# A change to a kernel

A Trainium2 kernel in raw Bass. Each change is traced through the code before it is run; then its result is given, and at the end why.

## The inputs

From the reference program:

~~~python
D_MODEL = 1024
BATCH = 1
SEQ = 256
DEPTH = 2
HEAD_DIM = 64
FOX_HEADS = 6
DIL_KV_HEADS = 4
DIL_PATTERNS = ((128, 1), (512, 4), (2048, 16))
DIL_Q_HEADS = DIL_KV_HEADS * len(DIL_PATTERNS)
MOBA_HEADS = 6
MOBA_BLOCK = 256
MOBA_TOPK = 3
Q_BLOCK = 128
ROPE_THETA = 500000.0
ROPE_DIM = HEAD_DIM // 4
N_BRANCH = 3
D_FF = -(-(8 * D_MODEL) // (3 * 256)) * 256
LN_EPS = 1e-5
DN_ALPHA = (2 * DEPTH) ** 0.25
DN_BETA = (8 * DEPTH) ** -0.25
IN_SIZES = (FOX_HEADS * HEAD_DIM, FOX_HEADS * HEAD_DIM, FOX_HEADS * HEAD_DIM, FOX_HEADS,
            DIL_Q_HEADS * HEAD_DIM, DIL_KV_HEADS * HEAD_DIM, DIL_KV_HEADS * HEAD_DIM,
            MOBA_HEADS * HEAD_DIM, MOBA_HEADS * HEAD_DIM, MOBA_HEADS * HEAD_DIM,
            N_BRANCH * D_MODEL)
D_IN = sum(IN_SIZES)
kernel_name = 'hybrid_fox_dilated_moba_deepnorm'
_drawn_inputs = setup_inputs
def setup_inputs(seed: int = 0) -> dict:
    key = jax.random.key(seed)
    ks = jax.random.split(key, 20)
    f32 = jnp.float32
    in_scales = (1.0, 1.0, DN_BETA, 0.1, 1.0, 1.0, DN_BETA, 1.0, 1.0, DN_BETA, 1.0)
    col_scale = jnp.concatenate([jnp.full((n,), sc, f32) for n, sc in zip(IN_SIZES, in_scales)])
    wa = FOX_HEADS * HEAD_DIM
    wb = DIL_KV_HEADS * HEAD_DIM
    wc = MOBA_HEADS * HEAD_DIM
    nrm = lambda k, shp: jax.random.normal(k, shp, f32)
    return {
        'x': nrm(ks[0], (BATCH, SEQ, D_MODEL)),
        'ln_in_g': 1.0 + 0.02 * nrm(ks[1], (D_MODEL,)),
        'ln_in_b': 0.02 * nrm(ks[2], (D_MODEL,)),
        'w_in': nrm(ks[3], (DEPTH, D_MODEL, D_IN)) * D_MODEL ** -0.5 * col_scale,
        'b_f': jax.random.uniform(ks[4], (DEPTH, FOX_HEADS), f32, 2.0, 6.0),
        'w_pa': nrm(ks[5], (DEPTH, wa, D_MODEL)) * wa ** -0.5,
        'w_pb': nrm(ks[6], (DEPTH, wb, D_MODEL)) * wb ** -0.5,
        'w_pc': nrm(ks[7], (DEPTH, wc, D_MODEL)) * wc ** -0.5,
        'w_o': nrm(ks[8], (DEPTH, D_MODEL, D_MODEL)) * D_MODEL ** -0.5 * DN_BETA,
        'ln1_g': 1.0 + 0.02 * nrm(ks[9], (DEPTH, D_MODEL)),
        'ln1_b': 0.02 * nrm(ks[10], (DEPTH, D_MODEL)),
        'w_gate': nrm(ks[11], (DEPTH, D_MODEL, D_FF)) * D_MODEL ** -0.5,
        'w_up': nrm(ks[12], (DEPTH, D_MODEL, D_FF)) * D_MODEL ** -0.5,
        'w_down': nrm(ks[13], (DEPTH, D_FF, D_MODEL)) * D_FF ** -0.5 * DN_BETA,
        'ln2_g': 1.0 + 0.02 * nrm(ks[14], (DEPTH, D_MODEL)),
        'ln2_b': 0.02 * nrm(ks[15], (DEPTH, D_MODEL)),
    }
def setup_inputs(seed=0):
    import zlib
    import numpy as np
    out = dict(_drawn_inputs(seed))
    spreads = {}
    factors = {'b_f': 32.824}
    for name, (base, spread) in spreads.items():
        noise = np.random.default_rng([zlib.crc32(name.encode()), seed]).standard_normal(out[name].shape)
        drawn = base * np.exp(spread * noise) if base else spread * noise
        out[name] = __import__('jax').numpy.asarray(drawn.astype(out[name].dtype))
    for name, factor in factors.items():
        out[name] = (out[name] * factor).astype(out[name].dtype)
    return out
~~~

## The kernel

This version passes the check below. Parts that the changes do not touch are left out, as marked.

~~~python
import math
from contextlib import ExitStack
import concourse.bass as bass
from concourse import mybir
F32 = mybir.dt.float32
F32R = mybir.dt.float32r
I32 = mybir.dt.int32
ALU = mybir.AluOpType
ACT = mybir.ActivationFunctionType
P = 128
D_MODEL, SEQ, DEPTH = 1024, 256, 2
HEAD_DIM, ROPE_HALF = 64, 8
ROPE_THETA = 500000.0
FOX_HEADS, DIL_KV_HEADS, MOBA_HEADS = 6, 4, 6
DIL_PATTERNS = ((128, 1), (512, 4), (2048, 16))
GROUPS = len(DIL_PATTERNS)
D_FF = 2816
LN_EPS = 1e-5
ALPHA = (2 * DEPTH) ** 0.25
SCALE = HEAD_DIM ** -0.5
TT = SEQ // P
KT = D_MODEL // P
NW = 512
D_IN = 6662
GATE0 = D_IN - 3 * D_MODEL
BIG = 1e30
TOP = 3e38
QKV = [
# ... lines 29 to 37 left out
BRANCH_KT = [3, 2, 3]
BRANCH_HEADS = [FOX_HEADS, DIL_KV_HEADS, MOBA_HEADS]
K_PAIR = [3, 6, 3]
HI_SLOTS, RAW_SLOTS = 5, 3
PAIRS = [h // 2 for h in BRANCH_HEADS]
HELD = 3
STAGES = 2
FFN_CHUNKS = D_FF // 256
def layer_pieces(layer, w):
    def rows(m, k0, nk, c0, width):
        return m[layer, k0 * P:(k0 + nk) * P, c0:c0 + width].rearrange("(k p) n -> p k n", p=P)
    out = {}
    order = []
    def piece(name, transfers, nk, cols):
        out[name] = (transfers, nk, cols)
        order.append(name)
    for c, (c0, width, _) in enumerate(QKV):
        for half in range(2):
            piece(("qkv", c, half), [(rows(w["w_in"], 4 * half, 4, c0, width), 0, width)], 4, width)
    for b, name in enumerate(("w_pa", "w_pb", "w_pc")):
        for n in range(2):
# ... lines 59 to 66 left out
    def gate_up(c):
        for half in range(2):
            piece(("gu", c, half), [(rows(w["w_gate"], 4 * half, 4, c * 256, 256), 0, 256),
                                    (rows(w["w_up"], 4 * half, 4, c * 256, 256), 256, 256)], 4, NW)
    def down(c):
        piece(("down", c), [(rows(w["w_down"], 2 * c, 2, 0, D_MODEL), 0, D_MODEL)], 2, D_MODEL)
# ... lines 73 to 83 left out
    def __init__(self):
        self.n = {}
    def next(self, key):
        self.n[key] = self.n.get(key, 0) + 1
        return self.n[key]
def write_plan(orders, base):
    plan = []
    count = Counts()
    aux = [0]
    gu_use = [0]
    def bank(b):
        return b, count.next(("bank", b))
    def aux_bank():
        aux[0] += 1
        return bank(6 + aux[0] % 2)
    def turn(src, buf, k0, nk, t, dst, dst_k0, ready):
        use = aux_bank()
        plan.append(("turn", src, buf, k0, nk, t, dst, dst_k0, use, ready, count.next("turn")))
        return use
    total = sum(len(o) for o in orders)
    split_next = [0]
    lo_waiting = []
    def split_hi():
        i = split_next[0]
        if i < total:
            plan.append(("hi", i, release.get(i - HI_SLOTS)))
            lo_waiting.append(i)
            split_next[0] += 1
    freed = [0]
    def split_lo():
        if lo_waiting:
            plan.append(("lo", lo_waiting.pop(0)))
    release = {}
    def mm(i, t, lhs, outs, frees, lhs_ready, full=()):
        while lo_waiting and lo_waiting[0] <= i:
            split_lo()
        split_lo()
        if freed[0]:
            freed[0] -= 1
            split_hi()
        plan.append(("mm", i, t, lhs, outs, frees and not full, lhs_ready, full))
        if frees:
            release[i] = ("filled", full[-1]) if full else ("used", count.next("used"))
            freed[0] += 1
    norm = [0]
    def statistics(srcs, times):
        plan.append(("statistics", list(srcs.items()), times))
    def scale(t):
        norm[0] += 1
        norm_n[t] = norm[0]
        plan.append(("scale", t, norm[0]))
    def split_to(i):
        while lo_waiting and lo_waiting[0] <= i:
            split_lo()
    A, B, C, D, E, F = 1, 3, 4, 3, 2, 2
    def second_norm(blocks, piece0):
        if blocks == A:
            split_to(piece0 + D)
            scale(1)
        if blocks == B:
            turn_x(1, 0)
        if blocks == C:
            turn_x(1, 1)
    turned = {}
    norm_n = {}
    def turn_x(t, *halves):
        for j in halves:
            turned[t, j] = turn("x", 0, 4 * j, 4, t, "act", 4 * j, ("x", 2 * (norm_n[t] - 1) + j + 1))
    statistics({t: None for t in range(TT)}, 1)
    scale(0)
    split_hi()
# ... lines 155 to 159 left out
    for _ in range(HI_SLOTS - 2):
# ... lines 161 to 163 left out
    for layer, order in enumerate(orders):
        at = {name: base[layer] + n for n, name in enumerate(order)}
        g0 = 3 * layer
        units = [(b, p, t) for b in range(3) for p in range(PAIRS[b]) for t in range(TT)]
        stage_of = {}
        tick_at = [0]
        def tick():
            k = tick_at[0]
            tick_at[0] += 1
            if 0 <= k - 1 < len(units) and stage_of[k - 1]["b"] == 1:
                plan.append(("sum", stage_of[k - 1]))
            if 0 <= k - 2 < len(units):
                d = stage_of[k - 2]
                d["pt"] = aux_bank()
                d["last"] = k - 2 == len(units) - 1
                plan.append(("turn_p", d))
            if k < len(units):
                b, p, t = units[k]
                u = layer * len(units) + k
                stage_of[k] = dict(b=b, p=p, t=t, s=[bank(4), bank(5)], u=u, w=(t + 1) * P,
                                   sum_n=count.next("sum") if b == 1 else 0, s2=None)
                stage_of[k]["qk"] = qk_last[b]
                plan.append(("scores", stage_of[k], g0 + b, layer))
        def half_tick():
            k = tick_at[0] - 1
            if 0 <= k < len(units) and stage_of[k]["b"] == 1 and stage_of[k]["t"]:
                stage_of[k]["s2"] = [bank(4), bank(5)]
                plan.append(("scores2", stage_of[k], g0 + 1))
            if 0 <= k - 2 < len(units):
                d = stage_of[k - 2]
                d["o"] = aux_bank()
                plan.append(("values", d, g0 + d["b"]))
                if d["p"] == PAIRS[d["b"]] - 1:
                    last_y[d["b"], d["t"]] = d["o"]
                    y_due.append((d["b"], d["t"]))
        y_due = []
        last_y = {}
        qk_last = {}
        y_turned = {}
        later = []
        mid = [False]
        def attend(ticks):
            due = y_due[:1]
            del y_due[:1]
            if ticks and mid[0]:
                half_tick()
                mid[0] = False
            elif ticks and tick_at[0] < len(units) + 2:
                tick()
                mid[0] = True
            for b, t in due:
                y_turned[b, t] = turn("y", 0, 0, BRANCH_KT[b], t, "y", 3 * ((g0 + b) % 2),
                                      ("bank", last_y[b, t]))
        def flush():
            todo, later[:] = list(later), []
            for f in todo:
                f()
        def qkv_done(c, t, use):
            segs = []
            col = 0
            for kind, b, first, width in QKV[c][2]:
                segs.append((kind, b, first, col, width))
                col += width
            ev = None
            for kind, b, first, col, width in segs:
                if kind == "qk":
                    staged[0] += 1
                    ev = dict(e=staged[0], b=b, pair=first, np=width // P, t=t, rope=b > 0, g=g0 + b, col=col)
            plan.append(("spread", layer, c, t, use, segs, ev, g0))
            if ev is not None:
                ev["rope_n"] = count.next("rope") if ev["rope"] else 0
                ev["use"] = use
                events.append(ev)
                ev["prev"] = events[-1 - STAGES] if len(events) > STAGES else None
                def turn_qk(ev=ev):
                    ev["bank"] = aux_bank()
                    qk_last[ev["b"]] = ev["bank"]
                    plan.append(("turn_qk", ev))
                later.append(turn_qk)
        def qkv(c, t, halves, use, frees, tick_too):
            for half in halves:
                mm(at[("qkv", c, half)], t, ("act", 4 * half), [(use, 0, QKV[c][1], half == 0, half == 1)],
                   frees, turned[t, half], (use,) if half else ())
                if tick_too and not (half == 1):
                    if c == 3 and t == TT - 1:
                        plan.append(("forget_sum", layer, aux_bank()))
                    attend(c > 3)
                    flush()
            if halves[-1] == 1:
                if tick_too:
                    attend(True)
                flush()
                qkv_done(c, t, use)
        for t in range(TT):
            for c in range(2):
                use0 = bank(2 * c + t)
                for half in range(2):
                    if t == 0 and layer:
                        second_norm(2 * c + half, at[("qkv", 0, 0)])
                    if t == 0 and layer == 0 and 2 * c + half == E:
                        turn_x(1, 0)
                    if t == 0 and layer == 0 and 2 * c + half == F:
                        turn_x(1, 1)
                    qkv(c, t, (half,), use0, t == TT - 1, False)
            if t == 0 and layer:
                second_norm(4, 0)
            if t == 0 and layer == 0 and 4 == E:
                turn_x(1, 0)
            if t == 0 and layer == 0 and 4 == F:
                turn_x(1, 1)
        for c in range(2, len(QKV)):
            use = [bank(2 * (c % 2) + t) for t in range(TT)]
            for half in range(2):
                for t in range(TT):
                    qkv(c, t, (half,), use[t], t == TT - 1, c > 2)
            if c == 2:
                plan.append(("forget", layer, use[TT - 1]))
        merged_done = {}
        def gates(b):
            for n in range(2):
                use = [bank(2 * n + t) for t in range(TT)]
                for half in range(2):
                    for t in range(TT):
                        mm(at[("gate", b, n, half)], t, ("act", 4 * half), [(use[t], 0, NW, half == 0, half == 1)],
                           t == TT - 1, turned[t, half], (use[t],) if half else ())
                        if half:
                            plan.append(("gate", n, t, use[t], merged_done.get((n, t)) if b == 2 else None))
                        attend(True)
                        flush()
        def turn_merged(n, t):
            turned["m", n, t] = turn("merged", 0, 4 * n, 4, t, "act", 4 * n, ("merge", merged_done[n, t]))
        def proj(b):
            for n in range(2):
                for t in range(TT):
                    use = bank(2 * n + t)
                    if (b, n, t) == (2, 1, 0):
                        turn_merged(0, 0)
                    mm(at[("proj", b, n)], t, ("y", 3 * ((g0 + b) % 2)), [(use, 0, NW, True, True)],
                       t == TT - 1, y_turned[b, t], (use,))
                    plan.append(("merge", b, n, t, use))
                    if b > 0:
                        merged_done[n, t] = count.next("merge")
                    attend(True)
            if b == 2:
                turn_merged(0, 1)
# ... lines 309 to 312 left out
        for t in range(TT):
            wo_use[t] = [bank(2 * n + t) for n in range(2)]
            for half in range(2):
                for n in range(2):
                    if t == 1 and half == 1 and n == 1:
                        turn_x(0, 0)
                    mm(at[("wo", half, n)], t, ("act", 4 * half), [(wo_use[t][n], 0, NW, half == 0, half == 1)],
                       t == TT - 1, turned["m", half, t], (wo_use[t][n],) if half else ())
                    if half == 0 and t == 0:
                        turn_merged(1, n)
            if t:
# ... lines 324 to 328 left out
        def gu_bank():
            gu_use[0] += 1
            return bank(4 + gu_use[0] % 2)
        def gate_up(c, t, half, use, frees):
            mm(at[("gu", c, half)], t, ("act", 4 * half), [(use, 0, NW, half == 0, half == 1)],
               frees, turned[t, half], (use,) if half else ())
            if half:
                hid[c, t] = use
                plan.append(("hidden", c, t, use, count.next("hid")))
        def turn_hid(c, t):
            turned["h", c, t] = turn("hid", c % 2, 0, 2, t, "y", 2 * (c % 3), ("bank", hid[c, t]))
        down_use = {t: None for t in range(TT)}
        def down(c, t, frees):
            if c == 0:
                down_use[t] = [bank(2 * n + t) for n in range(2)]
            last = c == FFN_CHUNKS - 1
            mm(at[("down", c)], t, ("y", 2 * (c % 3)),
               [(down_use[t][n], n * NW, NW, c == 0, last) for n in range(2)],
               frees, turned["h", c, t], tuple(down_use[t]) if last else ())
        for t in range(TT):
            for c in range(2):
                use = gu_bank()
                for half in range(2):
                    if t == 0:
                        second_norm(2 * c + half, at[("gu", 0, 0)])
                    gate_up(c, t, half, use, t == TT - 1)
                if t or c:
                    turn_hid(*((c - 1, t) if c else (1, t - 1)))
            if t == 0:
                second_norm(4, 0)
        down(0, 0, False)
        down(0, 1, True)
        turn_hid(1, 1)
        for c in range(2, FFN_CHUNKS):
# ... lines 363 to 374 left out
        for t in range(TT):
            for c in range(FFN_CHUNKS - HELD, FFN_CHUNKS):
                if t == 0 and c > last - TT:
                    turn_hid(last, c - last + TT - 1)
                if c == last and t == TT - 1 and layer < DEPTH - 1:
                    turn_x(0, 0)
                down(c, t, t == TT - 1)
            if t and layer < DEPTH - 1:
                turn_x(0, 1)
            statistics({t: down_use[t]}, 1)
            if t == 0 or layer == DEPTH - 1:
                scale(t)
    return plan
TABLE_COLS = P + SEQ + GROUPS * SEQ + 2 * TT * ROPE_HALF
def norm_params(d, j):
    if j == 0:
        return d["ln_in_g"], d["ln_in_b"]
    layer, second = (j - 1) // 2, (j - 1) % 2
    name = "ln2" if second else "ln1"
    return d[name + "_g"][layer], d[name + "_b"][layer]
def trunk(nc, d):
    orders, pieces, base = [], [], []
    for layer in range(DEPTH):
        order, table = layer_pieces(layer, d)
        base.append(len(pieces))
        orders.append(order)
        pieces += [table[name] for name in order]
    PLAN = write_plan(orders, base)
    with ExitStack() as ctx:
        def sb(name, shape, dtype=F32):
            return ctx.enter_context(nc.sbuf_tensor(name, shape, dtype))
        def sem(name):
            return ctx.enter_context(nc.semaphore(name))
        bank = [ctx.enter_context(nc.psum_tensor(f"bank{b}", [P, 512], F32)) for b in range(8)]
# ... lines 409 to 414 left out
        lo = {n: sb(n + "_lo", [P, k, SEQ], F32R) for n, k in
              (("act", KT), ("y", 6))}
        values = [sb(f"values{s}", [P, TT, 384]) for s in range(2)]
        qk_hi = [sb(f"qk_hi{s}", [P, 8, SEQ], F32R) for s in range(2)]
        qk_lo = [sb(f"qk_lo{s}", [P, 8, SEQ], F32R) for s in range(2)]
# ... lines 420 to 451 left out
        col = 0
        def table(width):
            nonlocal col
            col += width
            return tables[:, col - width:col]
        ident = table(P)
        upper, pick_table = merged[0][:, 0:SEQ], merged[0][:, SEQ:SEQ + FOX_HEADS]
# ... lines 459 to 462 left out
        raw_full = [sem(f"raw_full{s}") for s in range(RAW_SLOTS)]
        filled = [sem(f"filled{b}") for b in range(8)]
        drained = [sem(f"drained{b}") for b in range(8)]
        hi_done = sem("hi_done")
# ... lines 467 to 492 left out
        for i, (transfers, _, _) in enumerate(pieces):
            so_far[i % RAW_SLOTS] += 16 * len(transfers)
            raw_count.append(so_far[i % RAW_SLOTS])
        def weights(ring, i, n_rows):
            _, nk, cols = pieces[i]
            return ring[i % n_rows][:, 0:nk * cols]
        def source(src, buf, k, t):
            if src == "x":
                return x[t][:, k * P:(k + 1) * P]
            if src == "y":
                return y[:, t, k * P:(k + 1) * P]
            if src == "merged":
                return merged[t][:, k * P:(k + 1) * P]
            return act_fn[2 * buf + t][:, 256 + k * P:256 + (k + 1) * P]
        def group_view(ap, groups, width):
            return ap[:, 0:groups * width].rearrange("p (g k) -> p g k", g=groups)
        block = ctx.enter_context(nc.Block())
        @block.sync
        def _(sp):
            def load_gain_bias(j):
                g, b = norm_params(d, j)
                if j % 2:
                    b_pt, n_pt = last_probs
                    sp.wait_ge(filled[b_pt], n_pt)
                elif j:
                    sp.wait_ge(x_ready, 2 * TT * j)
                sp.dma_start(gain_bias[:, 0, :], g.partition_broadcast(P)).then_inc(gb_loaded, 16)
                sp.dma_start(gain_bias[:, 1, :], b.partition_broadcast(P)).then_inc(gb_loaded, 16)
            last_probs = None
            for t in range(TT):
                sp.dma_start(x[t][:, :], d["x"][t * P:(t + 1) * P, :]).then_inc(x_loaded[t], 16)
            sp.dma_start(tables[:, 0:P], d["tables"][:, 0:P]).then_inc(ident_loaded, 16)
            load_gain_bias(0)
            norms, put_off = 0, None
            for step in PLAN:
                if step[0] == "hi":
# ... lines 529 to 532 left out
                    dst = weights(raw, i, RAW_SLOTS).rearrange("p (k n) -> p k n", k=nk)
                    for src, c0, width in transfers:
                        sp.dma_start(dst[:, :, c0:c0 + width], src).then_inc(raw_full[i % RAW_SLOTS], 16)
                    if put_off is not None:
                        put_off -= 1
                        if put_off == 0:
                            load_gain_bias(norms // TT)
                            put_off = None
                    if i == 2:
                        sp.dma_start(tables[:, P:], d["tables"][:, P:TABLE_COLS]).then_inc(tables_loaded, 16)
# ... lines 543 to 547 left out
                elif step[0] == "scale":
                    norms += 1
                    if norms % TT == 0 and (norms // TT) % 2 == 0 and norms // TT <= 2 * DEPTH:
                        put_off = RAW_SLOTS
                elif step[0] == "turn_p" and step[1]["last"]:
                    last_probs = step[1]["pt"]
                    put_off = RAW_SLOTS
# ... lines 555 to 561 left out
        def _(pool):
            own = 0
            def link(ins):
                nonlocal own
                own += 1
                ins.then_inc(pool_own, 1)
                pool.wait_ge(pool_own, own)
# ... lines 569 to 571 left out
            for step in PLAN:
                if step[0] == "spread" and step[6] is not None and step[6]["rope"]:
                    ev = step[6]
                    b, n = ev["use"]
                    heads = 2 * ev["np"]
                    t = ev["t"]
                    v = stage[ev["e"] % STAGES][:, 0:heads * HEAD_DIM].rearrange(
                        "p (h d) -> p h d", d=HEAD_DIM)[:, :, 0:2 * ROPE_HALF].rearrange(
                        "p h (a i) -> p h a i", a=2)
                    c4 = cos[:, t, :].unsqueeze(1).unsqueeze(1).broadcast_to([P, heads, 2, ROPE_HALF])
                    s4 = sin[:, t, :].unsqueeze(1).unsqueeze(1).broadcast_to([P, heads, 2, ROPE_HALF])
                    rc, rs = rope_cos[:, 0:heads], rope_sin[:, 0:heads]
                    pool.wait_ge(drained[b], n)
                    link(pool.tensor_tensor(rc, v, c4, ALU.mult))
                    link(pool.tensor_tensor(rs, v, s4, ALU.mult))
                    link(pool.tensor_tensor(v[:, :, 0, :], rc[:, :, 0, :], rs[:, :, 1, :], ALU.subtract))
                    pool.tensor_tensor(v[:, :, 1, :], rc[:, :, 1, :], rs[:, :, 0, :], ALU.add).then_inc(roped, 1)
                    pool.wait_ge(roped, ev["rope_n"])
                elif step[0] == "sum":
                    u = step[1]
                    w, pr = u["w"], both_probs[u["t"]]
                    pool.wait_ge(exp_done, 2 * u["u"] + 2)
                    link(pool.tensor_tensor(pr[:, :, 0:w], pr[:, :, 0:w], pr[:, :, w:2 * w], ALU.add))
                    pool.tensor_tensor(pr[:, :, 0:w], pr[:, :, 0:w], pr[:, :, 2 * w:3 * w],
                                       ALU.add).then_inc(summed, 1)
        @block.scalar
        def _(act):
            own = 0
            def link(ins):
                nonlocal own
                own += 1
                ins.then_inc(act_own, 1)
                act.wait_ge(act_own, own)
            for step in PLAN:
                kind = step[0]
                if kind == "hi":
                    i = step[1]
                    act.wait_ge(raw_full[i % RAW_SLOTS], raw_count[i])
                    if i >= HI_SLOTS:
                        how, r = step[2]
                        if how == "filled":
                            act.wait_ge(filled[r[0]], r[1])
                        else:
                            act.wait_ge(piece_used, r)
                    act.copy(weights(w_hi, i, HI_SLOTS), weights(raw, i, RAW_SLOTS)).then_inc(hi_done, 1)
                elif kind == "turn":
                    _, src, buf, k0, nk, t, dst, dk, (b, n), _, idx = step
                    act.wait_ge(filled[b], n)
                    act.copy(hi[dst][:, dk:dk + nk, t * P:(t + 1) * P],
                             group_view(bank[b], nk, P)).then_inc(turn_hi, 1)
                elif kind == "spread":
                    _, layer, c, t, (b, n), segs, ev, g0 = step
                    act.wait_ge(filled[b], n)
                    for s, (what, br, first, col0, width) in enumerate(segs):
                        src = bank[b][:, col0:col0 + width]
                        if what == "qk":
                            if ev["prev"] is not None:
                                pb_, pn = ev["prev"]["bank"]
                                act.wait_ge(filled[pb_], pn)
                            out = stage[ev["e"] % STAGES][:, 0:width]
                        elif what == "v":
                            out = values[(g0 + br) % 2][:, t, first:first + width]
                        else:
                            out = f_in[:, t, :]
                        ins = act.copy(out, src)
                    ins.then_inc(drained[b], 1)
                elif kind == "turn_qk":
                    ev = step[1]
                    b, n = ev["bank"]
                    act.wait_ge(filled[b], n)
                    act.copy(qk_hi[ev["g"] % 2][:, ev["pair"]:ev["pair"] + ev["np"], ev["t"] * P:(ev["t"] + 1) * P],
                             group_view(bank[b], ev["np"], P)).then_inc(qk_hi_done, 1)
                elif kind == "forget_sum":
                    _, layer, (b, n) = step
                    act.wait_ge(filled[b], n)
                    act.copy(cum_row[:, :], bank[b][:, 0:SEQ]).then_inc(cum_hi_done, 1)
                elif kind == "forget":
                    _, layer, _ = step
                    act.wait_ge(neg_abs_ready, layer + 1)
                    link(act.activation(f_exp[:, :, :], f_neg_abs[:, :, :], ACT.Exp))
                    act.activation(f_exp[:, :, :], f_exp[:, :, :], ACT.Ln, bias=1.0).then_inc(log_ready, 1)
                    if layer == 0:
                        act.wait_ge(tables_loaded, 48)
                        act.copy(upper_r[:, :], upper)
                        act.copy(pick[:, :], pick_table)
                        act.wait_ge(logf_zeroed, 2)
                    act.wait_ge(logf_ready, layer + 1)
                    act.copy(logf_hi[:, :, :].rearrange("p t (q c) -> p t q c", q=4)[:, :, :, 0:FOX_HEADS],
                             neg_logf[:, :, :].unsqueeze(2).broadcast_to([P, TT, 4, FOX_HEADS])
                             ).then_inc(logf_hi_done, 1)
                elif kind == "scores" and not (step[1]["b"] == 1 and step[1]["t"]) or kind == "scores2":
                    u = step[1]
                    for e, (b, n) in enumerate(u["s2"] or u["s"]):
                        slot = 2 * (u["u"] % 4) + e
                        pr = prob[u["t"]][e][:, 0:(GROUPS if u["b"] == 1 else 1) * u["w"]]
                        act.wait_ge(drained[b], n)
                        act.activation(pr, pr, ACT.Exp, bias=neg_max[:, slot:slot + 1], scale=-1.0,
                                       accum_out=denom[:, slot:slot + 1]).then_inc(exp_done, 1)
                elif kind == "turn_p":
                    u = step[1]
                    b, n = u["pt"]
                    act.wait_ge(filled[b], n)
                    act.copy(prob_t[:, 0:2 * u["w"]], bank[b][:, 0:2 * u["w"]]).then_inc(drained[b], 1)
                elif kind == "gate":
                    _, nh, t, (b, n), last_merge = step
                    act.wait_ge(filled[b], n)
                    if last_merge is not None:
                        act.wait_ge(merge_done, last_merge)
                    act.activation(act_fn[2 * nh + t][:, :], bank[b][:, :], ACT.Tanh, scale=0.5).then_inc(drained[b], 1)
                elif kind == "hidden":
                    _, c, t, (b, n), _ = step
                    act.wait_ge(filled[b], n)
                    act.activation(act_fn[2 * (c % 2) + t][:, 0:256], bank[b][:, 0:256],
                                   ACT.Silu).then_inc(silu_done, 1)
        @block.vector
        def _(dve):
            own = 0
            def mark(ins):
                nonlocal own
                own += 1
                ins.then_inc(dve_own, 1)
            def settle():
                dve.wait_ge(dve_own, own)
            def link(ins):
                mark(ins)
                settle()
            for step in PLAN:
# ... lines 699 to 704 left out
                elif kind == "turn":
                    _, src, buf, k0, nk, t, dst, dk, (b, n), _, idx = step
                    dve.wait_ge(turn_hi, idx)
                    dve.tensor_tensor(lo[dst][:, dk:dk + nk, t * P:(t + 1) * P], group_view(bank[b], nk, P),
                                      hi[dst][:, dk:dk + nk, t * P:(t + 1) * P].bitcast(F32),
                                      ALU.subtract).then_inc(drained[b], 1)
                elif kind == "turn_qk":
                    ev = step[1]
                    b, n = ev["bank"]
# ... lines 714 to 718 left out
                elif kind == "forget":
# ... lines 720 to 728 left out
                    link(dve.scalar_tensor_tensor(out=neg_logf[:, :, :], in0=f_in[:, :, :], scalar=0.0,
                                                  in1=f_exp[:, :, :], op0=ALU.min, op1=ALU.subtract))
                    dve.tensor_scalar(neg_logf[:, :, :], neg_logf[:, :, :], -1.0 / SCALE, None,
                                      ALU.mult).then_inc(logf_ready, 1)
                    dve.wait_ge(logf_hi_done, layer + 1)
                    at_heads = [m[:, :, :].rearrange("p t (q c) -> p t q c", q=4)[:, :, :, 0:FOX_HEADS]
                                for m in (logf_lo, logf_hi)]
                    dve.tensor_tensor(at_heads[0], neg_logf[:, :, :].unsqueeze(2).broadcast_to([P, TT, 4, FOX_HEADS]),
                                      at_heads[1].bitcast(F32), ALU.subtract).then_inc(logf_lo_done, 1)
                elif kind == "forget_sum":
                    _, layer, (b, n) = step
                    dve.wait_ge(cum_hi_done, layer + 1)
# ... lines 741 to 744 left out
                elif kind == "scores":
                    u = step[1]
                    t, w, k0 = u["t"], u["w"], SEQ - u["w"]
                    for e, (b, n) in enumerate(u["s"]):
                        slot = 2 * (u["u"] % 4) + e
                        pr = prob[u["t"]][e]
                        nm = neg_max[:, slot:slot + 1]
                        dve.wait_ge(filled[b], n)
                        if u["b"] == 1:
                            first = GROUPS if t == 0 else 2
                            dve.tensor_tensor_reduce(group_view(pr, GROUPS, w)[:, 0:first, :],
                                                     group_view(bank[b], first, w), dil_mask[:, 0:first, k0:SEQ],
                                                     -SCALE, TOP, ALU.add, ALU.min, nm).then_inc(drained[b], 1)
                        else:
                            dve.tensor_tensor_reduce(pr[:, 0:w], bank[b][:, 0:w], causal[:, k0:SEQ], -SCALE, TOP,
                                                     ALU.add, ALU.min, nm).then_inc(drained[b], 1)
                elif kind == "scores2":
                    u = step[1]
                    w = u["w"]
                    for e, (b, n) in enumerate(u["s2"]):
# ... lines 765 to 767 left out
                        dve.wait_ge(drained[b], n - 1)
                        dve.wait_ge(filled[b], n)
                        dve.tensor_tensor_reduce(group_view(pr, GROUPS, w)[:, 2, :], bank[b][:, 0:w],
                                                 dil_mask[:, 2, :], -SCALE, nm, ALU.add, ALU.min,
                                                 nm).then_inc(drained[b], 1)
                elif kind == "values":
                    u = step[1]
                    b, n = u["o"]
                    s0, h0 = 2 * (u["u"] % 4), 2 * u["p"] * HEAD_DIM
                    dve.wait_ge(filled[b], n)
                    link(dve.reciprocal(rdenom[:, s0:s0 + 2], denom[:, s0:s0 + 2]))
                    dve.tensor_tensor(y[:, u["t"], h0:h0 + 2 * HEAD_DIM].rearrange("p (e c) -> p e c", e=2),
# ... lines 780 to 782 left out
                elif kind == "merge":
                    _, br, nh, t, (b, n) = step
                    dve.wait_ge(filled[b], n)
                    out = merged[t][:, nh * NW:(nh + 1) * NW]
                    sig = act_fn[2 * nh + t][:, :]
                    if br == 0:
                        dve.scalar_tensor_tensor(out=out, in0=sig, scalar=1.0, in1=bank[b][:, :],
                                                 op0=ALU.add, op1=ALU.mult).then_inc(drained[b], 1)
                    else:
                        dve.scalar_tensor_tensor(out=sig, in0=sig, scalar=1.0, in1=bank[b][:, :],
                                                 op0=ALU.add, op1=ALU.mult).then_inc(drained[b], 1)
# ... lines 794 to 801 left out
                elif kind == "statistics":
                    _, uses, times = step
                    for t, src in uses:
                        if src is None:
                            dve.wait_ge(x_loaded[t], 16)
                        for nh in range(2):
                            xh = x[t][:, nh * NW:(nh + 1) * NW]
                            if src is not None:
                                b, n = src[nh]
                                dve.wait_ge(filled[b], n)
                                dve.scalar_tensor_tensor(out=xh, in0=xh, scalar=times * ALPHA, in1=bank[b][:, :],
                                                         op0=ALU.mult, op1=ALU.add).then_inc(drained[b], 1)
# ... lines 814 to 819 left out
                    for t, _ in uses:
                        mark(dve.tensor_scalar(var_eps[:, t:t + 1], mean_var[:, t, 1:2], times * times * LN_EPS,
                                               None, ALU.add))
                    settle()
                    for t, _ in uses:
                        mark(dve.tensor_scalar(rstd[:, t:t + 1].bitcast(I32), var_eps[:, t:t + 1].bitcast(I32), -0.5,
                                               float(0x5F3759DF), ALU.mult, ALU.add))
                        mark(dve.tensor_scalar(half_var[:, t:t + 1], var_eps[:, t:t + 1], -0.5, None, ALU.mult))
                    settle()
                    for _ in range(3):
# ... lines 830 to 851 left out
        def _(pe):
            def take(use):
                b, n = use
                if n > 1:
                    pe.wait_ge(drained[b], n - 1)
                return bank[b], filled[b]
            cum_use = {}
            pe.wait_ge(ident_loaded, 16)
            for step in PLAN:
                kind = step[0]
                if kind == "mm":
# ... lines 863 to 868 left out
                    for use, _, _, start, _ in outs:
                        if start:
                            take(use)
                    for o, (use, c0, width, start, stop) in enumerate(outs):
                        for k in range(nk):
                            xh = hi[lhs][:, k0 + k, t * P:(t + 1) * P]
                            xl = lo[lhs][:, k0 + k, t * P:(t + 1) * P]
                            for p, (a, w) in enumerate(((xh, wh), (xh, wl), (xl, wh))):
                                ins = pe.matmul(bank[use[0]][:, 0:width], a, w[:, k, c0:c0 + width],
                                                start=start and k == 0 and p == 0,
                                                stop=stop and k == nk - 1 and p == 2)
                        if use in full:
                            ins.then_inc(filled[use[0]], 1)
                    if frees:
                        ins.then_inc(piece_used, 1)
                elif kind == "turn":
                    _, src, buf, k0, nk, t, dst, dk, use, (what, r), idx = step
                    if what == "bank":
                        pe.wait_ge(drained[r[0]], r[1])
                    else:
                        pe.wait_ge({"x": x_ready, "merge": merge_done}[what], r)
                    out, done = take(use)
                    for k in range(nk):
                        ins = pe.transpose(out[:, k * P:(k + 1) * P], source(src, buf, k0 + k, t), ident)
                    ins.then_inc(done, 1)
                elif kind == "turn_qk":
                    ev = step[1]
                    if ev["rope"]:
                        pe.wait_ge(roped, ev["rope_n"])
                    else:
                        pe.wait_ge(drained[ev["use"][0]], ev["use"][1])
                    out, done = take(ev["bank"])
# ... lines 901 to 903 left out
                    ins.then_inc(done, 1)
                elif kind == "forget_sum":
                    _, layer, use = step
                    cum_use[layer] = use
# ... lines 908 to 914 left out
                elif kind in ("scores", "scores2"):
                    u, g = step[1], step[2]
                    br, pair, t, w = u["b"], u["p"], u["t"], u["w"]
                    qb, qn = u["qk"]
                    pe.wait_ge(drained[qb], qn)
                    uses = u["s"] if kind == "scores" else u["s2"]
                    if br == 0:
                        cb, cn = cum_use[step[3]]
                        pe.wait_ge(drained[cb], cn)
                    for use in uses:
                        take(use)
                    groups = [0]
                    if br == 1:
                        groups = [2] if kind == "scores2" else [0, 1] if t else [0, 1, 2]
                    for gi in groups:
                        off = 0 if kind == "scores2" else gi * w
                        q = pair + gi * PAIRS[1]
                        for p, (a, k) in enumerate(((qk_hi, qk_hi), (qk_hi, qk_lo), (qk_lo, qk_hi))):
                            for e, (b, n) in enumerate(uses):
                                rows = slice(e * HEAD_DIM, (e + 1) * HEAD_DIM)
                                ins = pe.matmul(bank[b][:, off:off + w], a[g % 2][rows, q, t * P:(t + 1) * P],
                                                k[g % 2][rows, K_PAIR[br] + pair, 0:w], start=p == 0,
                                                stop=p == 2 and br > 0)
                                if br and p == 2 and gi == groups[-1]:
                                    ins.then_inc(filled[b], 1)
                    if br == 0:
                        for e, (b, n) in enumerate(uses):
                            rows, h = slice(e * HEAD_DIM, (e + 1) * HEAD_DIM), 2 * pair + e
                            pe.matmul(bank[b][:, 0:w], pick[rows, h:h + 1].broadcast_to([HEAD_DIM, P]),
                                      cum_row[rows, 0:w], start=False, stop=True).then_inc(filled[b], 1)
                elif kind == "turn_p":
                    u = step[1]
                    if u["b"] == 1:
                        pe.wait_ge(summed, u["sum_n"])
                    else:
                        pe.wait_ge(exp_done, 2 * u["u"] + 2)
                    out, done = take(u["pt"])
# ... lines 952 to 956 left out
                    ins.then_inc(done, 1)
                elif kind == "values":
                    _, u, g = step
                    pb_, pn = u["pt"]
# ... lines 961 to 963 left out
                    for e in range(2):
                        h = 2 * u["p"] + e
                        for j in range(u["t"] + 1):
                            ins = pe.matmul(out[:, e * HEAD_DIM:(e + 1) * HEAD_DIM],
                                            prob_t[:, e * w + j * P:e * w + (j + 1) * P],
                                            values[g % 2][:, j, h * HEAD_DIM:(h + 1) * HEAD_DIM],
                                            start=j == 0, stop=j == u["t"])
                    ins.then_inc(done, 1)
def constant_tables():
    import numpy as np
    row = np.arange(P)[:, None]
    col = np.arange(SEQ)[None, :]
    f32 = np.float32
    ident = np.eye(P, dtype=f32)
# ... lines 978 to 982 left out
    freq = np.power(f32(ROPE_THETA), -np.arange(ROPE_HALF, dtype=f32) * f32(2.0) / f32(2 * ROPE_HALF)).astype(f32)
    angle = [(np.arange(t * P, (t + 1) * P, dtype=f32)[:, None] * freq[None, :]).astype(f32) for t in range(TT)]
    head = np.arange(FOX_HEADS)[None, :]
    pick = ((row % 32 == head) & (row // 64 == head % 2)).astype(f32)
    parts = [ident, causal, *dil, *[np.cos(a) for a in angle], *[np.sin(a) for a in angle], upper, pick]
    return np.ascontiguousarray(np.concatenate(parts, axis=1).astype(f32))
_INS = ["x", "ln_in_g", "ln_in_b", "w_in", "b_f", "w_pa", "w_pb", "w_pc", "w_o", "ln1_g", "ln1_b",
        "w_gate", "w_up", "w_down", "ln2_g", "ln2_b"]
def kernel(**inputs):
# ... lines 992 to 1002 left out
    for name, a in arrays.items():
        d[name[3:]] = nc.dram_tensor(name, a.shape, mybir.dt.from_np(a.dtype), kind="ExternalInput").ap()
    d["out"] = nc.dram_tensor("out", [SEQ, D_MODEL], F32, kind="ExternalOutput").ap()
# ... lines 1006 to 1009 left out
~~~

## The check

Each version is built for the chip and then run in the instruction-level simulator with its race detector on. The run must end, and the outputs must be finite and agree with the reference within bounds. A version can fail by a data race, a semaphore race, a deadlock, NaN or inf, wrong values, a read of memory that it has not written, or a refusal by the build. The simulator fills memory that was never written with NaN and refuses most reads of bytes that still belong to an earlier tile.

## Change 1, to the kernel above

~~~diff
--- before.py
+++ after.py
@@ -215,9 +215,11 @@
                 y_turned[b, t] = turn("y", 0, 0, BRANCH_KT[b], t, "y", 3 * ((g0 + b) % 2),
                                       ("bank", last_y[b, t]))
         def flush():
-            todo, later[:] = list(later), []
-            for f in todo:
-                f()
+            for entry in list(later):
+                entry[0] -= 1
+                if entry[0] == 0:
+                    later.remove(entry)
+                    entry[1]()
         def qkv_done(c, t, use):
             segs = []
             col = 0
@@ -239,19 +241,19 @@
                     ev["bank"] = aux_bank()
                     qk_last[ev["b"]] = ev["bank"]
                     plan.append(("turn_qk", ev))
-                later.append(turn_qk)
+                later.append([2 if c > 2 else 1, turn_qk])
         def qkv(c, t, halves, use, frees, tick_too):
             for half in halves:
                 mm(at[("qkv", c, half)], t, ("act", 4 * half), [(use, 0, QKV[c][1], half == 0, half == 1)],
                    frees, turned[t, half], (use,) if half else ())
                 if tick_too and not (half == 1):
-                    if c == 3 and t == TT - 1:
-                        plan.append(("forget_sum", layer, aux_bank()))
                     attend(c > 3)
                     flush()
             if halves[-1] == 1:
+                if (c, t) == (3, 0):
+                    plan.append(("forget_sum", layer, aux_bank()))
                 if tick_too:
-                    attend(True)
+                    attend(c > 3)
                 flush()
                 qkv_done(c, t, use)
         for t in range(TT):
~~~

### Trace

1. Hunks in order.
- `flush()`: entries now carry a countdown; a closure runs when it reaches 0. It touches plan order only.
- `later.append([2 if c > 2 else 1, turn_qk])`: turns of chunks above 2 run one flush later. Touches `stage`, aux banks 6/7, `qk_last`, `qk_hi`/`qk_lo`.
- `forget_sum` moves from (c 3, half 0, t 1) to (c 3, half 1, t 0). Touches an aux bank, `cum_row`, `cum_use`.
- The half-1 `attend(True)` becomes `attend(c > 3)`. The ticks, and with them `scores`, `turn_p` and `values`, start two attends later.

2. Flush loop. It iterates over `list(later)`, so `later.remove(entry)` is safe. c 0 and c 1 entries start at 1 and run at the next flush, as before. The c 3, t 0 entry is appended after the flush of (half 1, t 0). It drops to 1 at (half 1, t 1) and runs at (c 4, half 0, t 0). The t 1 entry runs at (c 4, half 0, t 1). Entries of the last chunk, if it has any, would run inside `gates(0)`, which flushes at every mm.

3. Is `stage` (2 slots) overwritten before its turn? `ev["prev"]` is event e-2, and ACT waits `filled[pb_]` to `pn` before its copy. For c 4, t 0, e-2 is c 3, t 0, planned at c 4 half 0, while the spread is planned at half 1. PE therefore reaches the turn first, and no cycle forms. A middle trip (c 5, t 0) has e-2 = c 4, t 0, turned at (c 5, half 0, t 0), also earlier. The rope on Pool is awaited by `roped`. This place holds.

4. `forget_sum`. The `forget` step is planned after c 2, so its log values precede the new position. The first `scores` now comes at c 4, after `cum_use[layer]` is set, and PE waits `drained[cb]`. `aux_bank()` is called as the step is appended, so bank counts follow plan order. ACT's wait uses the same tuple. Closed.

5. Attend numbering. QKV's lines are left out. The first 3590 columns (`GATE0`) at no more than 512 each need at least 8 chunks. Nine omitted lines, with the closing bracket, fit 8, so c runs 0 to 7. Attend 2j is tick j and attend 2j+1 is half-tick j.
- Before: c 3 holds attends 0-1, c 4 2-5, c 5 6-9, c 6 10-13, c 7 14-17.
- After: c 4 holds 0-3, c 5 4-7, c 6 8-11, c 7 12-15.

6. Are the query/key slots reused safely? `qk_hi[ev["g"] % 2]` shares a slot between branch 0 (g0) and branch 2 (g0+2). Fox unit 5 is scored at tick 5, attend 10, now (c 6, half 1, t 0). A c 6 turn is now planned at c 7. A c 5 turn comes at (c 6, half 0), by which time units 0 to 4 have been scored or are in the same call (tick 4 = attend 8). Which pairs a c 5 turn would carry is not printed; this stays open and is not needed below. For branch 1, the first unit is k = 6 at attend 12, in c 7, later than chunk 3 and 4 turns.

7. `values` has two slots as well: `values[(g0 + br) % 2][:, t, first:first + width]`. Branch 2 writes the slot that branch 0 reads. ACT's spread waits only `act.wait_ge(filled[b], n)` for a "v" segment. So the sole protection is that PE's fox `values` matmuls stand before the mm that raises `filled[b]`. The Trainium skill's TensorE page says matmuls start and complete in program order, so that argument is sound when the plan order is right.

8. Last fox reader: unit 5 = (0, 2, 1). Its `values` step comes at half-tick 7, `k - 2` = 5, attend 15.
- Before: attend 15 is (c 7, half 0, t 1). The mm of (c 7, half 1, t 0) follows, so its `filled` covers the read.
- This also says where the moba values can be: an earlier chunk would have been unprotected in the passing version, so the branch 2 "v" segment is in c 7.

9. After the change, the c 7 plan tail is:
- mm(half 0, t 0), attend 12: tick 6.
- mm(half 0, t 1), attend 13: half-tick 6, values of unit 4.
- mm(half 1, t 0), raising `filled[2]` (2*(7%2)+0 = 2); attend 14: tick 7, `turn_p` of unit 5, scores of unit 7; then spread(c 7, t 0).
- mm(half 1, t 1), raising `filled[3]`; attend 15: half-tick 7, `values` of unit 5; then spread(c 7, t 1).

Unit 5 reads `values[g % 2][:, j, h * HEAD_DIM:...]` for j = 0, 1 and h = 4, 5. Spread(c 7, t 0) writes [:, 0, ...] of the same slot once `filled[2]` is met, and that mm now precedes the read. Spread(c 7, t 1) writes [:, 1, ...] after `filled[3]`, again before the read in PE order.

10. Does another edge order them? PE's `values` consumes `prob_t`, which ACT drains in `turn_p` of unit 5, before the spread in ACT's stream. That orders PE's read after ACT's `turn_p` copy, not before or after the spread. ACT between the two does nothing for scores of unit 7: branch 1 with t = 1 has its exp deferred to `scores2`. DVE's `values` wait gives ACT nothing. No semaphore carries the read of unit 5 to the spread, or the spread to the read. The t 0 spread will probably land while PE still runs mm(half 1, t 1), so moba values would also replace the fox ones. The unordered accesses are met first.

11. Other consumers of tick timing. Unit 9 has its values at attend 23 and unit 15 at attend 35. After c 7, `gates(0)` spans attends 16-23, `proj(0)` 24-27 and `gates(1)` 28-35. Branch 0 turns of y come by attend 17, before `proj(0)`; branch 1's by 25; branch 2's by 37, in `proj(1)`. No missing key and no cycle appears.

12. Weighing. Stage reuse, the forget sum and the projections close. The two-attend delay removes the exact margin that guarded the shared `values` slot. ACT's c 7 spread and PE's unit 5 read of the fox values have no order, in both layers. Wrong numbers may follow, but the race detector should report the overlap first. The remaining doubt is the unseen QKV list. Forecast: a data race in SBUF.

Verdict before the run: it fails with a data race (chance of passing: 6 in 100).

### Result

The version failed with a data race.

~~~text
RaceCondition: Single-core race (core 0)
READ(values0) without proper synchronization with prior op WRITE(values0) which is Activation instruction #84, but this READ is only synchronized with Activation instructions through #82.
Prior Instruction I-775 : ACT TensorCopy wait:S[filled2]>=4 out=[dt.float32@values0_set:[[768, 128], [1, 384]]] in=[dt.float32@bank2_set:[[512, 128], [1, 384]]]  update:S[drained2]++1
Current Instruction I-3713 :  PE Matmult wait:S[drained6]>=14 out=[dt.float32@bank6_set:[[512, 128], [1, 64]]] in=[dt.float32@values0_set+256:[[768, 128], [1, 64]], dt.float32@prob_t_set:[[512, 128], [1, 128]]] start_tensor_calc=True stop_tensor_calc=False tile_size=(128, 128) tile_position=(0, 0) 
~~~

## Trying a fix

Steps 8 to 10 found it. The prior WRITE(values0), I-775, is ACT's copy of the moba values after `filled2`; the current READ, I-3713, is PE's unit 5 matmul (+256 = head 4). `attend(c > 3)` in half 1 drops two attends; the repair restores them.

~~~diff
--- before.py
+++ after.py
@@ -254,5 +254,5 @@
                     plan.append(("forget_sum", layer, aux_bank()))
                 if tick_too:
-                    attend(c > 3)
+                    attend(True)
                 flush()
                 qkv_done(c, t, use)
~~~

Attend 15, with unit 5's `values`, returns to (c 7, half 0, t 1), before both matmul groups that raise the filled counts of c 7. The moved `forget_sum` is appended before the attend of (c 3, half 1, t 0), so tick 0 finds `cum_use` set. The later turns still precede the spreads that reuse `stage`, and c 5 turns now follow tick 5. The main doubt is the left-out QKV layout and `forget_sum` lines; passing is likely. Chance of passing: 90 in 100.

The patched version passed the check.

The run confirms that restoring `attend(True)` in half 1 cures the race with the moved `forget_sum` and the later turns kept; the patched version was not run on a chip. It gives up the two-attend delay of the ticks. The run does not show that the delay could not stay: two extra attends planned before the c 7 half-1 matmuls might also restore the order, untested.

## Why change 1 failed

The deciding rule comes from the Trainium skill's architecture page: engines run independently and synchronize only through semaphores. Before the change, the fox reads stood in PE's stream ahead of the matmul group whose `filled` count released ACT's spread, so that one count covered them. A second wait covered unit 5's read as well: the turn of the fox `y` for t 1 was planned at attend 16, ahead of both spreads of c 7, and ACT's `act.wait_ge(filled[b], n)` for it is met only after PE has passed that read. After the change attend 16 lies in `gates(0)`, behind both spreads, so neither wait orders them; the patch brings both back. A chip can be harmed, since fox output may use moba values (not run).

The trace in hindsight. Step 9 decided it, with step 8 and with step 7's reading of ACT's wait for a "v" segment. Step 7's "sole protection" is false of the version before the change, where ACT's earlier wait for the t 1 turn of the fox `y` also ordered unit 5's read before the spreads. The message confirms the bank, slot, t and head offset.

Step 5's eight chunks and step 8's placing of the branch 2 "v" segment in c 7 were inferred from left-out lines. `filled2>=4` with a 384-wide write to `values0` bears out both. Step 10's absence of an edge leaned on left-out `values` waits; the message settles it by "only synchronized with Activation instructions through #82". Step 2's entries of the last chunk, step 3's claim about the events of c 3 to c 5, step 6's pairs and step 11's gate and projection order also rest on left-out lines. The patched version passed with the delayed turns and the moved `forget_sum`, which agrees with steps 3 and 4. It ran with the earlier tick numbering, so it does not test steps 6 and 11 as numbered after the change.

To carry over. When a plan change delays a reader of a two-slot buffer, recount whether the next writer of the slot still waits, directly or through other engines, for that reader or for an instruction that the reader's engine completes after it.
